# A change to a kernel

A Trainium2 kernel in Tile. Each change is traced through the code before it is run; then its result is given, and at the end why.

## The inputs

From the reference program:

~~~python
D_MODEL = 1024
BATCH = 1
SEQ = 256
DEPTH = 2
N_HEADS_MLA = 8
MLA_QK_NOPE = 64
MLA_QK_ROPE = 32
MLA_V = 64
MLA_Q_RANK = 768
MLA_KV_RANK = 256
MLA_QK = MLA_QK_NOPE + MLA_QK_ROPE
N_HEADS_SB = 8
SB_HEAD = 64
N_HEADS_MOBA = 8
MOBA_HEAD = 64
MOBA_BLOCK = 256
MOBA_TOPK = 3
MOBA_Q_CHUNK = 32
Q_BLOCK = 128
ROPE_THETA = 500000.0
PARTIAL_ROPE_DIM = MOBA_HEAD // 4
D_FF = 4 * D_MODEL
N_BRANCH = 3
EPS = 1e-6
NEG_INF = -1e30
W_MLA = N_HEADS_MLA * MLA_V
W_SB = N_HEADS_SB * SB_HEAD
W_MOBA = N_HEADS_MOBA * MOBA_HEAD
IN_SPLITS = (MLA_Q_RANK, MLA_KV_RANK, MLA_QK_ROPE, 3 * W_SB, 3 * W_MOBA, N_BRANCH * D_MODEL)
D_IN = sum(IN_SPLITS)
SPLIT_POINTS = [int(v) for v in np.cumsum(IN_SPLITS)[:-1]]
kernel_name = "hybrid_mla_stickbreak_moba_adaln"
_drawn_inputs = setup_inputs
def setup_inputs(seed: int = 0) -> dict:
    key = jax.random.key(seed)
    ks = jax.random.split(key, 24)
    f32 = jnp.float32
    def nrm(k, shape, fan_in):
        return jax.random.normal(k, shape, f32) * (fan_in ** -0.5)
    def gain(k, shape):
        return 1.0 + 0.02 * jax.random.normal(k, shape, f32)
    L = DEPTH
    return {
        "x": jax.random.normal(ks[0], (BATCH, SEQ, D_MODEL), f32),
        "c": jax.random.normal(ks[1], (BATCH, D_MODEL), f32),
        "positions": jnp.broadcast_to(jnp.arange(SEQ, dtype=jnp.int32)[None, :], (BATCH, SEQ)),
        "w_ada": nrm(ks[2], (L, D_MODEL, 6 * D_MODEL), D_MODEL),
        "b_ada": 0.02 * jax.random.normal(ks[3], (L, 6 * D_MODEL), f32),
        "norm1_g": gain(ks[4], (L, D_MODEL)),
        "norm2_g": gain(ks[5], (L, D_MODEL)),
        "w_in": nrm(ks[6], (L, D_MODEL, D_IN), D_MODEL),
        "q_norm_g": gain(ks[7], (L, MLA_Q_RANK)),
        "w_uq": nrm(ks[8], (L, MLA_Q_RANK, N_HEADS_MLA * MLA_QK), MLA_Q_RANK),
        "kv_norm_g": gain(ks[9], (L, MLA_KV_RANK)),
        "w_ukv": nrm(ks[10], (L, MLA_KV_RANK, N_HEADS_MLA * (MLA_QK_NOPE + MLA_V)), MLA_KV_RANK),
        "w_o_mla": nrm(ks[11], (L, W_MLA, D_MODEL), W_MLA),
        "w_o_sb": nrm(ks[12], (L, W_SB, D_MODEL), W_SB),
        "w_o_moba": nrm(ks[13], (L, W_MOBA, D_MODEL), W_MOBA),
        "w_out": nrm(ks[14], (L, D_MODEL, D_MODEL), D_MODEL),
        "w_ff1": nrm(ks[15], (L, D_MODEL, D_FF), D_MODEL),
        "w_ff2": nrm(ks[16], (L, D_FF, D_MODEL), D_FF),
        "final_norm_g": gain(ks[17], (D_MODEL,)),
    }
def setup_inputs(seed=0):
    import zlib
    import numpy as np
    out = dict(_drawn_inputs(seed))
    spreads = {}
    factors = {'norm1_g': 5.169, 'norm2_g': 2.8, 'q_norm_g': 8.0, 'kv_norm_g': 8.0, 'final_norm_g': 2.905}
    for name, (base, spread) in spreads.items():
        noise = np.random.default_rng([zlib.crc32(name.encode()), seed]).standard_normal(out[name].shape)
        drawn = base * np.exp(spread * noise) if base else spread * noise
        out[name] = __import__('jax').numpy.asarray(drawn.astype(out[name].dtype))
    for name, factor in factors.items():
        out[name] = (out[name] * factor).astype(out[name].dtype)
    return out
~~~

## The kernel

This version passes the check below.

~~~python
import math
from contextlib import ExitStack
import ml_dtypes
import numpy as np
import concourse.bass as bass
import concourse.tile as tile
from concourse import mybir
from concourse._compat import with_exitstack
F32 = mybir.dt.float32
F32R = mybir.dt.float32r
BF = mybir.dt.bfloat16
I32 = mybir.dt.int32
AF = mybir.ActivationFunctionType
OP = mybir.AluOpType
AX = mybir.AxisListType
L = 2
D = 1024
S = 256
KT = D // 128
EPS = 1e-6
NEG = -1e30
TWO_PI = 2.0 * math.pi
PI_SAFE = 3.1415925
MAGIC = 12582912.0
WS, WB, AHEAD = 3, 3, 2
SW = 4, 4
WARM = 20, 6, 12, 4
@with_exitstack
def trunk(ctx, tc, xT, cT, pos, inv, signs, masks, vecs, gfin, wada, win, wkpe, wuq, wukv, wo, wout, wff1, wff2, out):
    nc = tc.nc
    cpool = ctx.enter_context(tc.tile_pool(name="const", bufs=1))
    wpool = ctx.enter_context(tc.tile_pool(name="w", bufs=1))
    big = ctx.enter_context(tc.tile_pool(name="big", bufs=1))
    work = ctx.enter_context(tc.tile_pool(name="work", bufs=1))
    psum = ctx.enter_context(tc.tile_pool(name="psum", bufs=1, space=bass.MemoryType.PSUM))
    def mmps(name):
        return psum.tile([128, 2, 256], F32, name=name, tag="mm", bufs=3)
    def atps(name):
        return psum.tile([128, 2, 512], F32, name=name, tag="at", bufs=2)
    def msps(name):
        return psum.tile([128, 512], F32, name=name, tag="ms", bufs=1)
    def slot(name, dt=F32, shape=(128, 8, 256)):
        return big.tile(list(shape), dt, name=name, tag="slot", bufs=8)
    def t512(name, dt=F32):
        return work.tile([128, 2, 256], dt, name=name, tag="t512", bufs=4)
    def t768(name, dt=F32):
        return work.tile([128, 2, 384], dt, name=name, tag="t768", bufs=4)
    def t256(name):
        return work.tile([128, 256], F32, name=name, tag="t256", bufs=5)
    invs = cpool.tile([128, 2], F32, name="invs")
    x = cpool.tile([128, KT, S], F32, name="x")
    ct = cpool.tile([128, KT], F32, name="ct")
    cb = cpool.tile([128, D], F32, name="cb")
    vec = cpool.tile([128, L, 72], F32, name="vec")
    gf = cpool.tile([128, KT], F32, name="gf")
    posi = work.tile([128, S], I32, name="posi", tag="t256", bufs=5)
    msk = cpool.tile([128, 3, 128], BF, name="msk")
    ident_b, mask_sm, mask_sb = (msk[:, i, :] for i in range(3))
    csr = cpool.tile([128, 4, 128], F32R, name="csr")
    upper, rot_m, rot_b, neg_ones = (csr[:, i, :] for i in range(4))
    ident = cpool.tile([128, 128], F32, name="ident")
    minus = neg_ones.bitcast(F32)
    nc.sync.dma_start(ct, cT)
    nc.sync.dma_start(ident, signs[:, 3, :])
    def bc(ap):
        return ap[:, None, :].to_broadcast([128, 2, ap.shape[-1]])
    tab = cpool.tile([128, 4, S], F32, name="tab")
    cosm, cosb, sinm, sinb = (tab[:, i, :] for i in range(4))
    def table_angles():
        posf = t256("posf")
        nc.vector.tensor_copy(posf, posi)
        c1 = 6.28125
        c2 = np.array([TWO_PI - c1], np.float32).view(np.uint32)
        c2 = float((c2 & np.uint32(0xFFFFF000)).view(np.float32)[0])
        c3 = TWO_PI - c1 - c2
        ang = t512("ang")
        n = t512("turns")
        for i in range(2):
            nc.vector.tensor_scalar(ang[:, i, :], posf, invs[:, i:i + 1], None, op0=OP.mult)
        nc.vector.tensor_scalar(n, ang, 1.0 / TWO_PI, MAGIC, op0=OP.mult, op1=OP.add)
        nc.vector.tensor_scalar(n, n, MAGIC, None, op0=OP.subtract)
        for f in (c1, c2, c3):
            nc.vector.scalar_tensor_tensor(ang, n, -f, ang, op0=OP.mult, op1=OP.add)
        nc.vector.tensor_scalar(ang, ang, PI_SAFE, -PI_SAFE, op0=OP.min, op1=OP.max)
        return ang
    def tables(ang):
        nc.scalar.activation(tab[:, 0:2, :], ang, AF.Abs)
        nc.scalar.activation(tab[:, 2:4, :], ang, AF.Sin)
        nc.scalar.activation(tab[:, 0:2, :], tab[:, 0:2, :], AF.Sin, scale=-1.0, bias=quarter)
        nc.scalar.preload_act_table_set(joint)
    eps = cpool.tile([128, 1], F32, name="eps")
    nc.vector.memset(eps, EPS)
    quarter = cpool.tile([128, 1], F32, name="quarter")
    nc.vector.memset(quarter, math.pi / 2)
    joint = "natural_log_exp_and_others"
    tc.keep_in_program_order(nc.scalar.preload_act_table_set(joint))
    def sigmoid(dst, src, tmp):
        nc.scalar.activation(tmp, src, AF.Abs)
        nc.scalar.activation(tmp, tmp, AF.Exp, scale=-1.0)
        nc.scalar.activation(tmp, tmp, AF.Ln, bias=1.0)
        nc.vector.scalar_tensor_tensor(tmp, src, 0.0, tmp, op0=OP.min, op1=OP.subtract)
        nc.scalar.activation(dst, tmp, AF.Exp)
    tc.no_sync_barrier()
    class Job:
        def __init__(self, src, f, parts, raw=False):
            self.src, self.f, self.parts, self.raw = src, f, parts, raw
    jobs = []
    side = []
    state = {"dma": 0, "split": 0}
    PIECES = 4
    def fetch(i):
        job = jobs[i]
        job.ws = wpool.tile([128, 2048], F32, name="ws", tag="ws", bufs=WS)
        o = 0
        for src in (job.src if isinstance(job.src, list) else [job.src]):
            n = src.shape[-1]
            nc.sync.dma_start(job.ws[:, o:o + n], src)
            o += n
            yield
    def fetch_to(i):
        while state["dma"] <= min(i, len(jobs) - 1):
            for _ in fetch(state["dma"]):
                pass
            state["dma"] += 1
    def split_piece():
        i, pc = divmod(state["split"], PIECES)
        if i >= len(jobs):
            return
        job = jobs[i]
        if job.raw:
            state["split"] += PIECES
            return
        if pc == 0:
            job.wh = wpool.tile([128, 2048], F32R, name="wh", tag="wh", bufs=WB)
            job.wl = wpool.tile([128, 2048], F32R, name="wl", tag="wl", bufs=WB)
        n = job.f // PIECES
        a = slice(pc * n, pc * n + n)
        nc.scalar.activation(job.wh[:, a], job.ws[:, a], AF.Copy)
        nc.vector.tensor_sub(job.wl[:, a], job.ws[:, a], job.wh[:, a].bitcast(F32))
        state["split"] += 1
    def split_to(i, pc):
        while state["split"] < min(PIECES * i + pc, PIECES * len(jobs)):
            split_piece()
    def pump():
        for g in list(side[:2]):
            if g[1] > 0:
                g[1] -= 1
                continue
            try:
                g[1] = next(g[0])
            except StopIteration:
                side.remove(g)
    def drain():
        while side:
            pump()
    def spawn(g):
        side.append([g, 0])
    def run(i):
        job = jobs[i]
        fetch_to(i + WS - 1)
        n = len(job.parts)
        split_to(i, PIECES)
        for j, part in enumerate(job.parts):
            split_to(i + AHEAD, PIECES * j // n + 1)
            part(*((job.ws,) if job.raw else (job.wh, job.wl)))
            split_to(i + AHEAD, PIECES * (j + 1) // n)
            pump()
    def split(dh, dl, src):
        nc.scalar.activation(dh, src, AF.Copy)
        nc.vector.tensor_sub(dl, src, dh.bitcast(F32))
    mods = [cpool.tile([128, 48], F32, name=f"mod{l}") for l in range(L)]
    def ada(l, b, ws):
        for i in range(2):
            w = ws[:, i * D:i * D + D]
            nc.vector.scalar_tensor_tensor(w, w, 1.0, cb, op0=OP.mult, op1=OP.mult,
                                           accum_out=mods[l][:, 2 * b + i:2 * b + i + 1])
        s = slice(2 * b, 2 * b + 2)
        nc.vector.tensor_add(mods[l][:, s], mods[l][:, s], vec[:, l, s])
    def ada_jobs(l, chunk):
        for b in (2 * chunk, 2 * chunk + 1):
            pending.append(Job(wada[l, b], 2048, [lambda ws, b=b: ada(l, b, ws)], raw=True))
    pending = []
    every = {"n": 0, "k": 2}
    def add_job(job):
        jobs.append(job)
        every["n"] += 1
        if pending and every["n"] % every["k"] == 0:
            jobs.append(pending.pop(0))
    def flush():
        while pending:
            jobs.append(pending.pop(0))
    def col(l, sec, kt):
        return mods[l][:, sec * 8 + kt:sec * 8 + kt + 1]
    class Rms:
        def __init__(self, n):
            self.n, self.i, self.acc, self.late = n, 0, None, []
        def square(self, a, b, keep=False):
            sq = t512("sq")
            nc.scalar.activation(sq[:, 0, :], a, AF.Square)
            nc.scalar.activation(sq[:, 1, :], b, AF.Square)
            if keep:
                sq2 = t256("sqs")
                nc.vector.tensor_add(sq2, sq[:, 0, :], sq[:, 1, :])
                self.late.append(sq2)
            elif self.i == 0:
                self.acc = work.tile([128, S], F32, name="sacc", tag="rr", bufs=2)
                nc.vector.tensor_add(self.acc, sq[:, 0, :], sq[:, 1, :])
            else:
                nc.vector.tensor_add(sq[:, 0, :], sq[:, 0, :], sq[:, 1, :])
                nc.vector.tensor_add(self.acc, self.acc, sq[:, 0, :])
            self.i += 1
        def square_late(self, a):
            sq = t256("sql")
            nc.scalar.activation(sq, a, AF.Square)
            self.late.append(sq)
        def sum(self):
            self.ps = mmps("ssum")[:, 0, :]
            terms = ([self.acc] if self.acc is not None else []) + self.late
            for i, t in enumerate(terms):
                nc.tensor.matmul(self.ps, minus, t, start=i == 0, stop=i == len(terms) - 1)
        def root(self):
            v = t256("v")
            y = t256("y")
            nc.scalar.activation(y, self.ps, AF.Ln, scale=-1.0 / self.n, bias=eps)
            nc.vector.tensor_scalar(v, self.ps, -1.0 / self.n, EPS, op0=OP.mult, op1=OP.add)
            nc.scalar.activation(y, y, AF.Exp, scale=-0.5)
            nc.vector.tensor_mul(v, v, y)
            nc.vector.scalar_tensor_tensor(v, v, -0.5, y, op0=OP.mult, op1=OP.mult)
            r = work.tile([128, S], F32, name="rr", tag="rr", bufs=2)
            nc.vector.scalar_tensor_tensor(r, v, 1.5, y, op0=OP.add, op1=OP.mult)
            return r
    hh = cpool.tile([128, KT, S], F32R, name="hh")
    hl = cpool.tile([128, KT, S], F32R, name="hl")
    def x_pair(u):
        return x[:, 2 * u, :], x[:, 2 * u + 1, :]
    def gain(l, gofs, sc, ks=(0, KT), gs=None):
        if gs is None:
            gs = cpool.tile([128, KT], F32, name=f"gs{l}{sc}")
        a, b = ks
        nc.vector.scalar_tensor_tensor(gs[:, a:b], mods[l][:, sc * 8 + a:sc * 8 + b], 1.0,
                                       vec[:, l, gofs + a:gofs + b], op0=OP.add, op1=OP.mult)
        return gs
    def modulate(l, r, gs, sh, ks=range(KT)):
        ts = {}
        for k in list(ks) + [None]:
            if k is not None:
                ts[k] = t256("ht")
                nc.vector.scalar_tensor_tensor(ts[k], x[:, k, :], gs[:, k:k + 1], r, op0=OP.mult, op1=OP.mult)
                nc.scalar.activation(hh[:, k, :], ts[k], AF.Identity, bias=col(l, sh, k))
            if k is None or k > ks[0]:
                b = ks[-1] if k is None else k - 1
                nc.vector.scalar_tensor_tensor(hl[:, b, :], ts[b], col(l, sh, b), hh[:, b, :].bitcast(F32),
                                               op0=OP.add, op1=OP.subtract)
    def mm3(o, wh, wl, ah, al, first, last):
        nc.tensor.matmul(o, wh, ah, start=first, stop=False)
        nc.tensor.matmul(o, wh, al, start=False, stop=False)
        nc.tensor.matmul(o, wl, ah, start=False, stop=last)
    def half(ps, i, wh, wl, kts, ncol, c, ah, al):
        for k in range(kts):
            c0 = k * ncol + c
            mm3(ps[:, i, :], wh[:, c0:c0 + 128], wl[:, c0:c0 + 128], ah[:, k, :], al[:, k, :],
                k == 0, k == kts - 1)
    def job(src, f, kts, act, done, ncol=256, before=None, outer=False):
        cell = {}
        def part(j, i):
            def go(wh, wl):
                if i == 0:
                    if j == 0 and before:
                        before()
                    cell["ps"] = mmps("ps")
                ah, al = act()
                half(cell["ps"], i, wh, wl, kts, ncol, j * 256 + i * 128, ah, al)
                if i == 1:
                    done(cell["ps"], j)
            return go
        def both(wh, wl):
            ps = mmps("ps")
            ah, al = act()
            for k in range(kts):
                for i in range(2):
                    c = k * ncol + i * 128
                    for n, (w, a) in enumerate(((wh, ah), (wh, al), (wl, ah))):
                        nc.tensor.matmul(ps[:, i, :], w[:, c:c + 128], a[:, k, :],
                                         start=i == 0 and k == 0 and n == 0, stop=k == kts - 1 and n == 2,
                                         skip_group_check=True)
            done(ps, 0)
        if outer:
            add_job(Job(src, f, [both]))
            return
        add_job(Job(src, f, [part(j, i) for j in range(min(ncol, 512) // 256) for i in range(2)]))
    def v_job(src, cell, u, done=None):
        st = {}
        def part(t):
            def go(wh, wl):
                if t == 0:
                    if u == 0:
                        cell["v"] = work.tile([128, 2, 512], F32, name="v", tag="v", bufs=2)
                    st["ps"] = mmps("vps")
                ps = st["ps"]
                for k in range(KT):
                    s = slice(k * 256, k * 256 + 256)
                    mm3(ps[:, t, :], hh[:, k, t * 128:t * 128 + 128], hl[:, k, t * 128:t * 128 + 128],
                        wh[:, s], wl[:, s], k == 0, k == KT - 1)
                if t == 1:
                    nc.scalar.activation(cell["v"][:, :, u * 256:u * 256 + 256], ps, AF.Copy)
                    if done:
                        done()
            return go
        add_job(Job(src, 2048, [part(0), part(1)]))
    def v_part(ps, t, wh, wl, o, ks):
        for k in ks:
            s = slice(o, o + 256)
            o += 256
            for n, (a, w) in enumerate(((hh, wh), (hh, wl), (hl, wh))):
                nc.tensor.matmul(ps[:, t, :], a[:, k, t * 128:t * 128 + 128], w[:, s],
                                 start=t == 0 and k == 0 and n == 0,
                                 stop=k == KT - 1 and n == 2, skip_group_check=True)
    def first_jobs(qk_done, sbv, start):
        banks = {}
        def bank(u):
            if u not in banks:
                if u < 4:
                    t = atps("first")
                    for n in range(2):
                        banks[u + n] = t[:, n, :].rearrange("p (a b) -> p a b", b=256)
                else:
                    banks[u] = mmps("first")
            return banks[u]
        def part(u, i, o, q):
            def go(wh, wl):
                ps = bank(u)
                ks = range(2 * q, 2 * q + 2)
                if u < 4:
                    for k in ks:
                        c = o + (k - 2 * q) * 256 + i * 128
                        for n, (w, a) in enumerate(((wh, hh), (wh, hl), (wl, hh))):
                            nc.tensor.matmul(ps[:, i, :], w[:, c:c + 128], a[:, k, :],
                                             start=i == 0 and k == 0 and n == 0,
                                             stop=k == KT - 1 and n == 2, skip_group_check=True)
                    if q == 3 and i:
                        qk_done(u)(ps, 0)
                else:
                    v_part(ps, i, wh, wl, o, ks)
                    if q == 3 and i:
                        if u == 4:
                            sbv["v"] = work.tile([128, 2, 512], F32, name="v", tag="v", bufs=2)
                        nc.scalar.activation(sbv["v"][:, :, (u - 4) * 256:(u - 3) * 256], ps, AF.Copy)
                        if u == 5:
                            start()
            return go
        for q in range(4):
            for us in (range(4), range(4, 6)):
                jobs.append(Job([win[0, u][:, q * 512:q * 512 + 512] for u in us], 512 * len(us),
                                [part(u, i, 512 * (u - us[0]), q) for u in us for i in range(2)]))
    def av(pT, v, p, oh, ol):
        po = mmps("po")
        for h in range(2):
            d = slice(64 * h, 64 * h + 64)
            vc = slice(p * 128 + 64 * h, p * 128 + 64 * h + 64)
            nc.tensor.matmul(po[d, 0, :], v[:, 0, vc], pT[:, h, 0:256], start=True, stop=False,
                             tile_position=(0, 64 * h))
        for h in range(2):
            d = slice(64 * h, 64 * h + 64)
            vc = slice(p * 128 + 64 * h, p * 128 + 64 * h + 64)
            nc.tensor.matmul(po[d, 0, 128:256], v[:, 1, vc], pT[:, h, 256:384], start=False, stop=True,
                             tile_position=(0, 64 * h))
        split(oh[:, p, :], ol[:, p, :], po[:, 0, :])
    def masked(ps, cols, mask, stop):
        nc.tensor.matmul(ps[:, cols], ident_b, mask, start=False, stop=stop, skip_group_check=True)
    def sb_attn(qk, v, p, out):
        z = atps("z")
        for s in range(2):
            for h in range(2):
                d = slice(64 * h, 64 * h + 64)
                q, k = qk[d, 2 * p, :], qk[d, 2 * p + 1, :]
                if s == 0:
                    nc.tensor.matmul(z[:, h, 0:256], k[:, 0:128], q, start=True, stop=False, skip_group_check=True)
                else:
                    nc.tensor.matmul(z[:, h, 256:384], k[:, 128:256], q[:, 128:256], start=False, stop=False,
                                     skip_group_check=True)
        for h in range(2):
            for c in (0, 256):
                masked(z[:, h, :], slice(c, c + 128), mask_sb, True)
        l = t768("l")
        zv = z[:, :, 0:384]
        nc.scalar.activation(l, zv, AF.Abs)
        nc.scalar.activation(l, l, AF.Exp, scale=-1.0)
        nc.scalar.activation(l, l, AF.Ln, bias=1.0)
        nc.vector.scalar_tensor_tensor(l, zv, 0.0, l, op0=OP.max, op1=OP.add)
        lh, ll = t768("lh", F32R), t768("ll", F32R)
        split(lh, ll, l)
        yield 1
        for h in range(2):
            for o, n, w, c in ((0, 256, upper, 0), (128, 128, neg_ones, 256), (256, 128, upper, 256)):
                for t in (lh, ll):
                    nc.tensor.matmul(z[:, h, o:o + n], w, t[:, h, c:c + n], start=False, stop=t is ll,
                                     skip_group_check=True)
        a = t768("a")
        nc.scalar.activation(a, zv, AF.Exp)
        yield 0
        av(a, v, p, *out)
    def sm_attn(qs, ks, v, p, o, scale):
        s = atps("s")
        for h in range(2):
            nc.tensor.matmul(s[:, h, 0:128], qs[h][:, 0:128], ks[h][:, 0:128], start=True, stop=False,
                             skip_group_check=True)
        for h in range(2):
            nc.tensor.matmul(s[:, h, 128:384], qs[h][:, 128:256], ks[h], start=False, stop=False,
                             skip_group_check=True)
        for h in range(2):
            for c in (0, 256):
                masked(s[:, h, :], slice(c, c + 128), mask_sm, True)
        st = work.tile([128, 12], F32, name="st", tag="st", bufs=4)
        nc.vector.tensor_reduce(st[:, 0:2], s[:, :, 0:128], axis=AX.X, op=OP.max)
        nc.vector.tensor_reduce(st[:, 2:4], s[:, :, 128:384], axis=AX.X, op=OP.max)
        nc.vector.tensor_scalar(st[:, 4:8], st[:, 0:4], -scale, None, op0=OP.mult)
        e = t768("e")
        for i, (a, b) in enumerate(((0, 128), (128, 384))):
            for h in range(2):
                c = 2 * i + h
                nc.scalar.activation(e[:, h, a:b], s[:, h, a:b], AF.Exp, scale=scale,
                                     bias=st[:, 4 + c:5 + c], accum_out=st[:, 8 + c:9 + c])
        yield 0
        nc.vector.reciprocal(st[:, 0:4], st[:, 8:12])
        for i, (a, b) in enumerate(((0, 128), (128, 384))):
            for h in range(2):
                c = 2 * i + h
                nc.vector.tensor_scalar(e[:, h, a:b], e[:, h, a:b], st[:, c:c + 1], None, op0=OP.mult)
        yield 0
        pt = atps("pt")
        for h in range(2):
            nc.tensor.transpose(pt[:, h, 0:128], e[:, h, 0:128], ident)
            nc.tensor.transpose(pt[:, h, 128:256], e[:, h, 128:256], ident)
            nc.tensor.transpose(pt[:, h, 256:384], e[:, h, 256:384], ident)
        pT = t768("pT")
        nc.scalar.activation(pT, pt[:, :, 0:384], AF.Copy)
        yield 0
        av(pT, v, p, *o)
    def otile(name):
        t = slot(name, F32R)
        return t[:, 0:4, :], t[:, 4:8, :]
    def hact():
        return hh, hl
    def rope(ps, dst, n, rot, co, si, t1=None):
        raw, rl = t512("raw", F32R), t512("rl", F32R)
        split(raw[:, :n, :], rl[:, :n, :], ps[:, :n, :])
        if t1 is None:
            t1 = t512("t1")
        nc.vector.tensor_mul(t1[:, :n, :], ps[:, :n, :], co[:, None, :].to_broadcast([128, n, S]))
        yield 0
        rp = mmps("rp")
        nc.tensor.matmul(rp[:, :n, :], rot, raw[:, :n, :], start=True, stop=False)
        nc.tensor.matmul(rp[:, :n, :], rot, rl[:, :n, :], start=False, stop=True)
        t2 = t512("t2")
        nc.vector.tensor_mul(t2[:, :n, :], rp[:, :n, :], si[:, None, :].to_broadcast([128, n, S]))
        dst(t1, t2)
    def seam_warm(n):
        if n:
            ps = mmps("warm").rearrange("p a b -> p (a b)")[:, :384]
        for _ in range(n):
            nc.tensor.matmul(ps, ident_b, msk.rearrange("p a b -> p (a b)"), start=True, stop=True)
    def layer(l):
        T = {}
        mark = len(jobs)
        def sb_done(p):
            def done(ps, j):
                if p == 0:
                    T["sbqk"] = slot("sbqk")
                nc.scalar.activation(T["sbqk"][:, 2 * p, :], ps[:, 0, :], AF.Copy, scale=0.125)
                nc.vector.tensor_copy(T["sbqk"][:, 2 * p + 1, :], ps[:, 1, :])
            return done
        sbv, mbv = {}, {}
        def start_sb():
            T["osb"] = otile("osb")
            for p in range(4):
                spawn(sb_attn(T["sbqk"], sbv["v"], p, T["osb"]))
        if l == 0:
            first_jobs(sb_done, sbv, start_sb)
        else:
            for p in range(4):
                job(win[l, p], 2048, KT, hact, sb_done(p), outer=p == 0)
            v_job(win[l, 4], sbv, 0)
            v_job(win[l, 5], sbv, 1, start_sb)
        def mb_done(p):
            def done(ps, j):
                if p == 0:
                    T["mbqk"] = slot("mbqk")
                def fin(t1, t2):
                    nc.vector.tensor_add(t1, t1, t2)
                side.insert(0, [rope(ps, fin, 2, rot_b, cosb, sinb, T["mbqk"][:, 2 * p:2 * p + 2, :]), 0])
            return done
        for c in range(4, 10) if l == 0 else range(6, 12):
            ada_jobs(l, c)
        for p in range(4):
            job(win[l, 6 + p], 2048, KT, hact, mb_done(p))
        def start_mb():
            T["omb"] = otile("omb")
            for p in range(4):
                qs = [T["mbqk"][64 * h:64 * h + 64, 2 * p, :] for h in range(2)]
                ks = [T["mbqk"][64 * h:64 * h + 64, 2 * p + 1, :] for h in range(2)]
                spawn(sm_attn(qs, ks, mbv["v"], p, T["omb"], 0.125))
        v_job(win[l, 10], mbv, 0)
        v_job(win[l, 11], mbv, 1, start_mb)
        def lat_norm(k0, n, gofs):
            lat, lh, ll = T["lat"], T["lh"], T["ll"]
            q = Rms(n * 128)
            for u in range(n // 2):
                q.square(lat[:, k0 + 2 * u, :], lat[:, k0 + 2 * u + 1, :])
                yield 0
            q.sum()
            r = q.root()
            yield 0
            for k in range(n):
                t = t256("lt")
                nc.vector.scalar_tensor_tensor(t, lat[:, k0 + k, :], vec[:, l, gofs + k:gofs + k + 1], r,
                                               op0=OP.mult, op1=OP.mult)
                split(lh[:, k0 + k, :], ll[:, k0 + k, :], t)
                if k % 2:
                    yield 0
        def lat_done(u):
            def done(ps, j):
                if u == 0:
                    T["lat"] = slot("lat")
                    T["lh"] = slot("lath", F32R)
                    T["ll"] = slot("latl", F32R)
                nc.scalar.activation(T["lat"][:, 2 * u:2 * u + 2, :], ps, AF.Copy)
                if u == 0:
                    side.insert(0, [lat_norm(0, 2, 70), 0])
                if u == 3:
                    side.insert(0, [lat_norm(2, 6, 64), 0])
            return done
        for u in range(4):
            job(win[l, 12 + u], 2048, KT, hact, lat_done(u))
        def gate_done(b, u):
            def done(ps, j):
                if u == 0:
                    T["g", b] = slot("gate")
                g = T["g", b][:, 2 * u:2 * u + 2, :]
                sigmoid(g, ps, g)
            return done
        def gates(b):
            for u in range(4):
                job(win[l, 16 + 4 * b + u], 2048, KT, hact, gate_done(b, u))
        def oproj(b, key, mode):
            def done(u2):
                def d(ps, j):
                    if mode == 0 and u2 == 0 and j == 0:
                        T["m"] = slot("merged")
                    if mode == 2 and u2 == 0 and j == 0:
                        T["mh"], T["ml"] = slot("mh", F32R), slot("ml", F32R)
                    m, g = T["m"], T["g", b]
                    s = slice(4 * u2 + 2 * j, 4 * u2 + 2 * j + 2)
                    if mode == 0:
                        nc.vector.tensor_mul(m[:, s, :], g[:, s, :], ps)
                    else:
                        t = t512("otmp")
                        nc.vector.tensor_mul(t, g[:, s, :], ps)
                        nc.vector.tensor_add(m[:, s, :], m[:, s, :], t)
                    if mode == 2:
                        split(T["mh"][:, s, :], T["ml"][:, s, :], m[:, s, :])
                return d
            for u2 in range(2):
                job(wo[l, b, u2], 2048, 4, lambda: T[key], done(u2), ncol=512,
                    before=(drain if mode == 2 and u2 == 0 else None))
        cell = {}
        def kpe(wh, wl):
            T["km"] = slot("km")
            ps = mmps("kpe")
            half(ps, 0, wh, wl, KT, 128, 0, hh, hl)
            def fin(raw, t2):
                nc.vector.tensor_add(raw[:, 0, :], raw[:, 0, :], t2[:, 0, :])
                nc.vector.tensor_copy(T["km"][64:96, :, :], raw[64:96, 0:1, :].to_broadcast([32, 8, 256]))
            side.insert(0, [rope(ps, fin, 1, rot_m, cosm, sinm), 0])
        add_job(Job(wkpe[l], 1024, [kpe]))
        gates(1)
        nope_done = lambda key: lambda u: lambda ps, j: [
            nc.scalar.activation(T[key][0:64, 4 * (u + j) + 2 * i + h, :], ps[64 * h:64 * h + 64, i, :], AF.Copy)
            for i in range(2) for h in range(2)]
        kv = []
        def ukv(j, i):
            def go(wh, wl):
                if i == 0:
                    cell["kn"] = mmps("kn")
                half(cell["kn"], i, wh, wl, 2, 1024, j * 256 + i * 128, T["lh"], T["ll"])
                if i == 1:
                    nope_done("km")(0)(cell["kn"], j)
            return go
        def mla_v(t):
            def go(wh, wl):
                if t == 0:
                    cell["mv"] = work.tile([128, 2, 512], F32, name="mv", tag="v", bufs=2)
                ps = mmps("mvps")
                for k in range(2):
                    s = slice(k * 1024 + 512, k * 1024 + 1024)
                    mm3(ps, T["lh"][:, k, t * 128:t * 128 + 128], T["ll"][:, k, t * 128:t * 128 + 128],
                        wh[:, s], wl[:, s], k == 0, k == 1)
                nc.scalar.activation(cell["mv"][:, t, :], ps.rearrange("p a b -> p (a b)"), AF.Copy)
            return go
        add_job(Job(wukv[l], 2048, [ukv(0, 0), ukv(0, 1), ukv(1, 0), ukv(1, 1), mla_v(0), mla_v(1)]))
        def qlat():
            return T["lh"][:, 2:8, :], T["ll"][:, 2:8, :]
        def qpe_done(ps, j):
            T["qm"] = slot("qm")
            def fin(raw, t2):
                nc.vector.tensor_add(raw, raw, t2)
                for i in range(2):
                    for h in range(4):
                        nc.vector.tensor_copy(T["qm"][64:96, 4 * i + h, :], raw[32 * h:32 * h + 32, i, :])
            side.insert(0, [rope(ps, fin, 2, rot_m, cosm, sinm), 0])
        def start_mla():
            T["omla"] = otile("omla")
            for p in range(4):
                qs = [T["qm"][0:96, 2 * p + h, :] for h in range(2)]
                ks = [T["km"][0:96, 2 * p + h, :] for h in range(2)]
                spawn(sm_attn(qs, ks, cell["mv"], p, T["omla"], 1.0 / math.sqrt(96.0)))
        def qn_done(u):
            def done(ps, j):
                nope_done("qm")(u)(ps, j)
                if u == 1:
                    start_mla()
            return done
        job(wuq[l, 0], 1536, 6, qlat, qpe_done)
        for u in range(2):
            job(wuq[l, 1 + u], 1536, 6, qlat, qn_done(u))
        oproj(1, "osb", 0)
        gates(2)
        oproj(2, "omb", 1)
        gates(0)
        oproj(0, "omla", 2)
        rms = {}
        def x_one(k, ps, sec):
            nc.vector.scalar_tensor_tensor(x[:, k, :], ps, col(l, sec, k), x[:, k, :], op0=OP.mult, op1=OP.add)
        def final(k, sec):
            if l + 1 < L or sec == 2:
                return
            if k == 0:
                rms["xg"] = slot("xg")
            nc.gpsimd.tensor_scalar(rms["xg"][:, k, :], x[:, k, :], gf[:, k:k + 1], None, op0=OP.mult)
        def x_done(u, ps, sec):
            if u == 0:
                rms["q"] = Rms(D)
            for i in range(2):
                x_one(2 * u + i, ps[:, i, :], sec)
                final(2 * u + i, sec)
            rms["q"].square(*x_pair(u))
        def x_last(i, ps, sec):
            def go():
                x_one(6 + i, ps, sec)
                final(6 + i, sec)
                rms["q"].square_late(x[:, 6 + i, :])
            if i == 0:
                go()
            else:
                rms["last"] = go
        def wout_done(u):
            return lambda ps, j: x_done(u, ps, 2)
        def mact():
            return T["mh"], T["ml"]
        def wout_last(i):
            def go(wh, wl):
                ps = mmps("xl")
                half(ps, 0, wh, wl, KT, 256, i * 128, T["mh"], T["ml"])
                x_last(i, ps[:, 0, :], 2)
            return go
        for u in range(3):
            job(wout[l, u], 2048, KT, mact, wout_done(u))
        add_job(Job(wout[l, 3], 2048, [wout_last(0), wout_last(1)]))
        flush()
        def seam(then):
            def go():
                drain()
                tc.no_sync_barrier()
                with tc.manual_schedule():
                    gs = gain(l, 56, 4) if then == 2 else gain(l + 1, 48, 1) if then == 1 else None
                    rms["last"]()
                    if then:
                        seam_warm(SW[0])
                    rms["q"].sum()
                    if then:
                        seam_warm(SW[1])
                    r = rms["q"].root()
                    if then == 2:
                        modulate(l, r, gs, 3)
                    elif then == 1:
                        modulate(l + 1, r, gs, 0)
                    else:
                        for u in range(4):
                            o = t512("out")
                            nc.vector.tensor_mul(o, rms["xg"][:, 2 * u:2 * u + 2, :], bc(r))
                            nc.sync.dma_start(out[:, 2 * u:2 * u + 2, :], o)
                tc.no_sync_barrier()
            return go
        ff = {}
        def f1_done(g, u):
            def done(ps, j):
                if u == 0:
                    ff["h"], ff["l"] = slot("fh", F32R), slot("fl", F32R)
                r = t512("rl")
                nc.scalar.activation(r, ps, AF.Relu)
                s = slice(2 * u, 2 * u + 2)
                nc.scalar.activation(ff["h"][:, s, :], r, AF.Square)
                nc.vector.tensor_mul(r, r, r)
                nc.vector.tensor_sub(ff["l"][:, s, :], r, ff["h"][:, s, :].bitcast(F32))
            return done
        def f2(g, u, i):
            def go(wh, wl):
                if g == 0 and u == 0 and i == 0:
                    ff["acc"] = [atps(f"ff{n}") for n in range(2)]
                if u == 0 and i == 0:
                    ff["cur"] = ff["nh"], ff["nl"]
                fh, fl = ff["cur"]
                if g == 0 and u == 3 and i == 1:
                    ff["xl"] = msps("xl")[:, 0:256]
                own = u == 3 and i == 1
                o = ff["xl"] if own else ff["acc"][u // 2][:, u % 2, i * 256:i * 256 + 256]
                for k in range(KT):
                    c0 = k * 256 + i * 128
                    st = g == 0 and k == 0 and (i == 0 or own)
                    en = g == 3 and k == KT - 1
                    nc.tensor.matmul(o, wh[:, c0:c0 + 128], fh[:, k, :], start=st, stop=False, skip_group_check=True)
                    nc.tensor.matmul(o, wh[:, c0:c0 + 128], fl[:, k, :], start=False, stop=False,
                                     skip_group_check=True)
                    nc.tensor.matmul(o, wl[:, c0:c0 + 128], fh[:, k, :], start=False, stop=en, skip_group_check=True)
                if g == 3 and u == 3:
                    x_last(i, o, 5)
                elif g == 3 and i == 1:
                    x_done(u, ff["acc"][u // 2][:, u % 2, :].rearrange("p (a b) -> p a b", b=256), 5)
            return go
        def ff1(g):
            for u in range(4):
                job(wff1[l, 4 * g + u], 2048, KT, hact, f1_done(g, u), outer=g == 0 and u == 0)
        def ff2(g):
            for u in (0, 2, 1, 3):
                add_job(Job(wff2[l, 4 * g + u], 2048, [f2(g, u, 0), f2(g, u, 1)]))
        hook(len(jobs), seam(2))
        if l == 0:
            for l2, c in ((0, 10), (0, 11), (1, 0), (1, 1), (1, 2), (1, 3), (1, 4), (1, 5)):
                ada_jobs(l2, c)
        ff1(0)
        def latch():
            ff["nh"], ff["nl"] = ff["h"], ff["l"]
        hook(len(jobs), latch)
        ff1(1)
        ff2(0)
        hook(len(jobs), latch)
        ff1(2)
        ff2(1)
        hook(len(jobs), latch)
        ff1(3)
        ff2(2)
        hook(len(jobs), latch)
        ff2(3)
        flush()
        hook(len(jobs), seam(1 if l + 1 < L else 0))
    hooks = {}
    def hook(i, f):
        hooks.setdefault(i, []).append(f)
    for l in range(L):
        layer(l)
    with tc.manual_schedule():
        wsrc = csr[:, 0:2, :].bitcast(BF).rearrange("p a b -> p (a b)")
        nc.gpsimd.memset(wsrc, 0.0)
        neg = t256("neg")
        nc.gpsimd.memset(neg[:, :128], -1.0)
        nc.gpsimd.tensor_copy(neg_ones, neg[:, :128])
        first_ada = {}
        def ada_fetch(q):
            for b in (4 + q, q):
                t = slot("adaw").rearrange("p a b -> p (a b)")
                nc.sync.dma_start(t, wada[0, b])
                first_ada[b] = t
        for h in range(2):
            nc.sync.dma_start(x[:, 4 * h:4 * h + 4, :], xT[:, 4 * h:4 * h + 4, :])
        ada_fetch(0)
        nc.sync.dma_start(vec, vecs)
        fetch_to(1)
        nc.sync.dma_start(invs, inv)
        nc.sync.dma_start(posi, bass.AP(tensor=pos.tensor, offset=pos.offset, ap=[[0, 128], [1, S]]))
        ada_fetch(1)
        fetch_to(2)
        ada_fetch(2)
        wps = mmps("warm").rearrange("p a b -> p (a b)")
        def warm(n):
            for _ in range(n):
                nc.tensor.matmul(wps, wsrc[:, :128], wsrc, start=True, stop=True)
        warm(WARM[0])
        cd = cpool.tile([128, KT], F32, name="cd")
        nc.scalar.activation(cd, ct, AF.Exp, scale=-1.0)
        nc.vector.tensor_scalar(cd, cd, 1.0, None, op0=OP.add)
        nc.vector.reciprocal(cd, cd)
        nc.vector.tensor_mul(cd, cd, ct)
        diag = work.tile([128, KT, 128], F32, name="diag", tag="v", bufs=2)
        for k in range(KT):
            nc.vector.tensor_scalar(diag[:, k, :], ident, cd[:, k:k + 1], -1.0, op0=OP.mult, op1=OP.mult)
        cps = atps("cps")
        for h in range(2):
            nc.tensor.matmul(cps[:, h, :], minus, diag[:, 4 * h:4 * h + 4, :], start=True, stop=True)
        warm(WARM[1])
        rq = Rms(D)
        for u in range(4):
            rq.square(*x_pair(u), keep=True)
            if u in (0, 1):
                nc.scalar.activation(cb[:, 512 * u:512 * u + 512], cps[:, u, :], AF.Copy)
        rq.sum()
        warm(WARM[2])
        ada(0, 4, first_ada[4])
        r = rq.root()
        ada(0, 0, first_ada[0])
        nc.gpsimd.dma_start(csr[:, 0:3, :], signs[:, 0:3, :])
        def start_job(i):
            split_to(i, PIECES)
            for part in jobs[i].parts:
                part(jobs[i].wh, jobs[i].wl)
        gs0 = gain(0, 48, 1, (0, 2))
        for q in range(4):
            if q:
                ada(0, 4 + q, first_ada[4 + q])
                ada(0, q, first_ada[q])
                gain(0, 48, 1, (2 * q, 2 * q + 2), gs0)
            if q < 3:
                split_to(2 * q, 1)
            modulate(0, r, gs0, 0, range(2 * q, 2 * q + 2))
            if q < 3:
                start_job(2 * q)
                start_job(2 * q + 1)
                fetch_to(2 * q + 4)
                if q == 0:
                    ada_fetch(3)
                    nc.sync.dma_start(msk, masks)
                    nc.sync.dma_start(gf, gfin)
                    ang = table_angles()
                if q == 1:
                    tables(ang)
    tc.no_sync_barrier()
    for i in range(6, len(jobs)):
        for f in hooks.get(i, []):
            f()
        run(i)
    for f in hooks.get(len(jobs), []):
        f()
def constants():
    f = np.float32
    sg = np.zeros((128, 4, 128), f)
    mk = np.zeros((128, 3, 128), f)
    p = np.arange(128)
    q, k = p[:, None], p[None, :]
    sg[:, 0] = np.where(q >= k, -1.0, 0.0)
    for i, group, half in ((1, 32, 16), (2, 64, 8)):
        for g0 in range(0, 128, group):
            for j in range(half):
                sg[g0 + half + j, i, g0 + j] = -1.0
                sg[g0 + j, i, g0 + half + j] = 1.0
    sg[:, 3] = np.eye(128, dtype=f)
    mk[:, 0] = np.eye(128, dtype=f)
    mk[:, 1] = np.where(k <= q, 0.0, NEG)
    mk[:, 2] = np.where(q < k, 0.0, NEG)
    theta = f(500000.0)
    inv_m = theta ** (-np.arange(0, 32, 2, dtype=f) / f(32))
    inv_b = theta ** (-np.arange(0, 16, 2, dtype=f) / f(16))
    inv = np.stack([inv_m[p % 16], np.where(p % 64 < 16, inv_b[p % 8], f(0))], axis=1)
    return np.ascontiguousarray(inv, dtype=f), sg, mk.astype(ml_dtypes.bfloat16)
def pack(w, cols, kt=None):
    k, n = w.shape[-2:]
    w = w.reshape(w.shape[:-2] + (k // 128, 128, n // cols, cols))
    ax = list(range(w.ndim - 4))
    b = w.ndim - 4
    w = w.transpose(ax + [b + 2, b + 1, b, b + 3])
    return np.ascontiguousarray(w.reshape(w.shape[:-2] + (-1,)))
def columns(v):
    v = v.reshape(v.shape[:-1] + (-1, 128))
    return np.swapaxes(v, -1, -2)
def layout(i):
    a = {k: np.asarray(v) for k, v in i.items()}
    d = {}
    d["xT"] = np.ascontiguousarray(a["x"][0].T.reshape(KT, 128, S).transpose(1, 0, 2))
    d["cT"] = np.ascontiguousarray(columns(a["c"][0]))
    d["pos"] = np.ascontiguousarray(a["positions"])
    d["inv"], d["signs"], d["masks"] = constants()
    vec = np.concatenate([columns(a[n]) for n in ("b_ada", "norm1_g", "norm2_g", "q_norm_g", "kv_norm_g")], axis=-1)
    d["vecs"] = np.ascontiguousarray(vec.transpose(1, 0, 2))
    d["gfin"] = np.ascontiguousarray(columns(a["final_norm_g"]))
    w = a["w_ada"].reshape(L, D, 24, 2, 128).transpose(0, 2, 4, 3, 1)
    d["wada"] = np.ascontiguousarray(w.reshape(L, 24, 128, 2048))
    w = a["w_in"]
    ql, ckv, kpe, sb, mb, gt = np.split(w, [768, 1024, 1056, 2592, 4128], axis=-1)
    def heads(t):
        q, k, v = np.split(t, 3, axis=-1)
        qk = np.stack([q.reshape(L, D, 4, 128), k.reshape(L, D, 4, 128)], axis=3).reshape(L, D, 1024)
        return np.concatenate([qk, v], axis=-1)
    d["win"] = pack(np.concatenate([heads(sb), heads(mb), ckv, ql, gt], axis=-1), 256)
    d["wkpe"] = pack(np.concatenate([kpe] * 4, axis=-1), 128)[:, 0]
    uq = a["w_uq"].reshape(L, 768, 8, 96)
    d["wuq"] = pack(np.concatenate([uq[..., 64:].reshape(L, 768, 256), uq[..., :64].reshape(L, 768, 512)],
                                   axis=-1), 256)
    ukv = a["w_ukv"].reshape(L, 256, 8, 128)
    d["wukv"] = pack(np.concatenate([ukv[..., :64].reshape(L, 256, 512), ukv[..., 64:].reshape(L, 256, 512)],
                                    axis=-1), 1024)[:, 0]
    d["wo"] = pack(np.stack([a["w_o_mla"], a["w_o_sb"], a["w_o_moba"]], axis=1), 512)
    d["wout"] = pack(a["w_out"], 256)
    d["wff1"] = pack(a["w_ff1"], 256)
    w = a["w_ff2"].reshape(L, 4, 1024, 1024)
    d["wff2"] = np.ascontiguousarray(pack(w, 256).reshape(L, 16, 128, 2048))
    return d
NAMES = ["xT", "cT", "pos", "inv", "signs", "masks", "vecs", "gfin", "wada", "win", "wkpe", "wuq", "wukv", "wo", "wout",
         "wff1", "wff2"]
def kernel(**inputs):
    import concourse.bacc as bacc
    from concourse.bass_utils import run_bass_kernel_spmd
    d = layout(inputs)
    nc = bacc.Bacc("TRN2", target_bir_lowering=False, num_devices=1)
    args = [nc.dram_tensor(n, d[n].shape, mybir.dt.from_np(d[n].dtype), kind="ExternalInput").ap() for n in NAMES]
    o = nc.dram_tensor("outT", (128, KT, S), F32, kind="ExternalOutput").ap()
    with tile.TileContext(nc) as tc:
        trunk(tc, *args, o)
    r = run_bass_kernel_spmd(nc, [{n: d[n] for n in NAMES}], core_ids=[0])
    y = np.asarray(r.results[0]["outT"])
    return np.ascontiguousarray(y.transpose(1, 0, 2).reshape(D, S).T)[None]
~~~

## The check

Each version is built for the chip and then run in the instruction-level simulator with its race detector on. The run must end, and the outputs must be finite and agree with the reference within bounds. A version can fail by a data race, a semaphore race, a deadlock, NaN or inf, wrong values, a read of memory that it has not written, or a refusal by the build. The simulator fills memory that was never written with NaN and refuses most reads of bytes that still belong to an earlier tile. Tile gives a tile its slot at its first write; tiles of one tag take their slots in the order in which the code first writes them, while other ready work may be reordered; a deadlock over slots is found when the kernel is built.

## Change 1, to the kernel above

~~~diff
--- before.py
+++ after.py
@@ -24,7 +24,7 @@
 MAGIC = 12582912.0
 WS, WB, AHEAD = 3, 3, 2
 SW = 4, 4
-WARM = 20, 6, 12, 4
+WARM = 8, 4, 24
 @with_exitstack
 def trunk(ctx, tc, xT, cT, pos, inv, signs, masks, vecs, gfin, wada, win, wkpe, wuq, wukv, wo, wout, wff1, wff2, out):
     nc = tc.nc
@@ -68,20 +68,22 @@
     cosm, cosb, sinm, sinb = (tab[:, i, :] for i in range(4))
     def table_angles():
         posf = t256("posf")
-        nc.vector.tensor_copy(posf, posi)
+        eng = nc.gpsimd
+        angs = [t768("angs").rearrange("p a b -> p (a b)")[:, :512].rearrange("p (a b) -> p a b", b=S) for _ in range(3)]
+        eng.tensor_copy(posf, posi)
         c1 = 6.28125
         c2 = np.array([TWO_PI - c1], np.float32).view(np.uint32)
         c2 = float((c2 & np.uint32(0xFFFFF000)).view(np.float32)[0])
         c3 = TWO_PI - c1 - c2
-        ang = t512("ang")
-        n = t512("turns")
+        ang, n, t = angs
         for i in range(2):
-            nc.vector.tensor_scalar(ang[:, i, :], posf, invs[:, i:i + 1], None, op0=OP.mult)
-        nc.vector.tensor_scalar(n, ang, 1.0 / TWO_PI, MAGIC, op0=OP.mult, op1=OP.add)
-        nc.vector.tensor_scalar(n, n, MAGIC, None, op0=OP.subtract)
+            eng.tensor_scalar(ang[:, i, :], posf, invs[:, i:i + 1], None, op0=OP.mult)
+        eng.tensor_scalar(n, ang, 1.0 / TWO_PI, MAGIC, op0=OP.mult, op1=OP.add)
+        eng.tensor_scalar(n, n, MAGIC, None, op0=OP.subtract)
         for f in (c1, c2, c3):
-            nc.vector.scalar_tensor_tensor(ang, n, -f, ang, op0=OP.mult, op1=OP.add)
-        nc.vector.tensor_scalar(ang, ang, PI_SAFE, -PI_SAFE, op0=OP.min, op1=OP.max)
+            eng.tensor_scalar(t, n, f, None, op0=OP.mult)
+            eng.tensor_sub(ang, ang, t)
+        eng.tensor_scalar(ang, ang, PI_SAFE, -PI_SAFE, op0=OP.min, op1=OP.max)
         return ang
     def tables(ang):
         nc.scalar.activation(tab[:, 0:2, :], ang, AF.Abs)
@@ -199,9 +201,7 @@
             nc.scalar.activation(sq[:, 0, :], a, AF.Square)
             nc.scalar.activation(sq[:, 1, :], b, AF.Square)
             if keep:
-                sq2 = t256("sqs")
-                nc.vector.tensor_add(sq2, sq[:, 0, :], sq[:, 1, :])
-                self.late.append(sq2)
+                self.late += [sq[:, 0, :], sq[:, 1, :]]
             elif self.i == 0:
                 self.acc = work.tile([128, S], F32, name="sacc", tag="rr", bufs=2)
                 nc.vector.tensor_add(self.acc, sq[:, 0, :], sq[:, 1, :])
@@ -763,6 +763,7 @@
         neg = t256("neg")
         nc.gpsimd.memset(neg[:, :128], -1.0)
         nc.gpsimd.tensor_copy(neg_ones, neg[:, :128])
+        ang = table_angles()
         first_ada = {}
         def ada_fetch(q):
             for b in (4 + q, q):
@@ -828,8 +829,7 @@
                     ada_fetch(3)
                     nc.sync.dma_start(msk, masks)
                     nc.sync.dma_start(gf, gfin)
-                    ang = table_angles()
-                if q == 1:
+                if q == 2:
                     tables(ang)
     tc.no_sync_barrier()
     for i in range(6, len(jobs)):
~~~

### Trace

1. The diff, hunk by hunk.
- `WARM` becomes `8, 4, 24`: counts of warm-up matmuls into `wps` (tag `mm`).
- `table_angles`: every op moves from VectorE to GpSimd. `ang` and `n` leave tag `t512` for views of three `t768` tiles, with a new scratch `t`. The fused multiply-add becomes `tensor_scalar` plus `tensor_sub`.
- `Rms.square` with `keep=True`: the `sqs` tile (tag `t256`) and its add are removed. `late` now holds both halves of each `sq` (tag `t512`, 4 slots).
- `ang = table_angles()` is inserted right after `nc.gpsimd.tensor_copy(neg_ones, neg[:, :128])`. It reads `posi` and `invs`.
- The old call at `q == 0` is removed, and `tables(ang)` moves from `q == 1` to `q == 2`.

2. `WARM`. The uses are `warm(WARM[0])`, `warm(WARM[1])` and `warm(WARM[2])`. Index 3 is never read, so three entries suffice. Each matmul has `start=True, stop=True` into `wps`, which nothing reads.

3. Shapes in `table_angles`. A `t768` tile is [128, 2, 384] fp32. Flattened it has 768 columns, `[:, :512]` keeps 512, and `b=S` gives [128, 2, 256], the same shape as before. All operands (`posf`, `posi`, `invs`, `angs`) are SBUF tiles, so the Trainium skill's rule in "PSUM — Partial Sum Buffer" that GpSimd cannot touch PSUM is not met here. A GpSimd `tensor_scalar` with a per-partition pointer already appears in `final`. Whether the int32-to-fp32 `tensor_copy` and the two-op forms are accepted on GpSimd is not printed, and nothing is concluded from it.

4. GpSimd neighbours. Before the new block stand `memset(wsrc)`, `memset(neg[:, :128])` and the copy to `neg_ones`. After it comes `nc.gpsimd.dma_start(csr[:, 0:3, :], signs[:, 0:3, :])`. The Trainium skill, "GPSIMD Engine Reference", warns that consecutive instructions are no barrier between cores when one core reads partitions another wrote. Every op in the chain is elementwise on the same partition, so each core reads only its own 16 partitions.

5. Arithmetic. Previously `ang = n*(-f) + ang`, now `t = n*f` and `ang = ang - t`. The largest angle is position 255 with inv 1.0, so n is at most round(255/2π) = 41, six bits. `c1 = 6.28125` has 8 significant bits and `c2` is masked to 12, so both products are exact in fp32. `c3*41` is tiny, and its rounding is far below the final angle's resolution. Given correct inputs the angles match.

6. Who writes `posi` and `invs` before the moved read? The declarations are `posi = work.tile([128, S], I32, name="posi", tag="t256", bufs=5)` and `invs = cpool.tile([128, 2], F32, name="invs")`. Their only writers are `nc.sync.dma_start(invs, inv)` and `nc.sync.dma_start(posi, bass.AP(...))`. Code order inside the `manual_schedule` block after the change:
- three GpSimd ops on `wsrc`, `neg`, `neg_ones`;
- `ang = table_angles()`: `eng.tensor_copy(posf, posi)`, then `eng.tensor_scalar(ang[:, i, :], posf, invs[:, i:i + 1], ...)` for i = 0, 1;
- two `x` DMAs, `ada_fetch(0)`, the `vec` DMA, `fetch_to(1)`;
- only then the DMAs into `invs` and `posi`.
Earlier lines write only `ct`, `ident`, `eps` and `quarter`. `layer(l)` builds jobs and hooks and issues no instruction. In the passing version the call sat at `q == 0`, long after both DMAs.

7. Does anything make the copy wait for the later DMA? Tile takes dependencies from the access history in code order. At `eng.tensor_copy(posf, posi)` the history of `posi` is empty, so there is no read-after-write edge. The later DMA is a write after this read and, if anything, is held behind it. The same holds for `invs`. So the first instruction of `table_angles` reads 256 int32 per partition of a tile that no instruction has written. Since a tile gets its slot at its first write, `posi` has no written slot at that point either; `neg` and `posf` are the only `t256` tiles written. How the builder places such a read is not printed. The printed lines show a read of never-written memory on every schedule, for `posi` first and `invs` two instructions later.

8. Downstream of that read, should it be let through. NaN in `invs` makes `ang` NaN at the first multiply. `min`/`max` with `PI_SAFE` may or may not clamp it; the Trainium skill does not say. `tab` then holds NaN or wrong cos and sin, and `rope` carries it into MoBA and MLA q and k. Both outcomes come after the read in step 7.

9. `t512` slots with `keep=True`. The loop `for u in range(4)` allocates four `sq` tiles, u = 0 to 3, all live until `rq.sum()`. With `bufs=4` that fills the tag exactly. Is another `t512` tile live? `ang` and `turns` have moved to `t768`, and `ada`, `root` and `modulate` use none. The jobs at q = 0..2 run parts with no `done` call, since those need `q == 3`. The four tiles release after the sum's matmuls, and no cycle forms.

10. `rq.sum()`. `acc` is None, so `terms` has 8 entries of [128, 256] fp32. `start=i == 0, stop=i == len(terms) - 1` gives one group in `mmps("ssum")[:, 0, :]`, summing all 8 k-tiles against `minus`. Each half was written by its `Square`. In `mm`, `wps`, `ssum` and the two `first` banks for u = 4, 5 fit 3 slots once `wps` frees after `warm(WARM[2])`, an order the change leaves alone.

11. `t256` slots (5). Written in code order: `neg`, `posf`, `posi`, then `v`, `y`, then `ht` tiles. The four `sqs` tiles are gone, so pressure falls. `neg` and `posf` free early.

12. `t768` slots (4). Three are taken; `n` and `t` free after the last subtraction, `ang` after `tables(ang)` at `q == 2`. The next user is `sb_attn`, spawned in job 7 after the barrier. No shortage arises.

13. `tables(ang)` at `q == 2` lies inside `if q < 3`, so it still runs once. It ends with `preload_act_table_set(joint)`. Outside `tables`, `tab` is first read by `rope` in the MoBA jobs, later in code order, so it is written before use.

14. Weighing. Steps 2, 4, 5 and 9 to 13 close; step 3 leaves the GpSimd forms open. The certain fault is step 7: `eng.tensor_copy(posf, posi)` and the `invs` reads come before the only DMAs that fill those tiles, on every schedule. NaN or wrong rotary tables (step 8) would follow only later. A build-time stop over a tile read before it has a slot is possible but rests on unprinted builder behaviour. The forecast is a failure on a read of memory never written.

Verdict before the run: it reads memory that it has not written, or goes out of bounds (chance of passing: 3 in 100).

### Result

The version read memory that it had not written, or went out of bounds.

~~~text
RuntimeError: Attempt to read data for sbuf tensor posi_76 (id: 12) accessed memory that's uninitialized
~~~

## Trying a fix

Steps 6 and 7 found it: posi_76 in the message is the `posi` that `eng.tensor_copy(posf, posi)` reads before its DMA. The repair must put the call after both DMAs, `invs` included; moving the call alone leaves the input loads' order unchanged.

~~~diff
--- before.py
+++ after.py
@@ -764,5 +764,4 @@
         nc.gpsimd.memset(neg[:, :128], -1.0)
         nc.gpsimd.tensor_copy(neg_ones, neg[:, :128])
-        ang = table_angles()
         first_ada = {}
         def ada_fetch(q):
@@ -778,4 +777,5 @@
         nc.sync.dma_start(invs, inv)
         nc.sync.dma_start(posi, bass.AP(tensor=pos.tensor, offset=pos.offset, ap=[[0, 128], [1, S]]))
+        ang = table_angles()
         ada_fetch(1)
         fetch_to(2)
~~~

Both reads now follow their only writers in code order, so Tile makes GpSimd wait for the DMAs. The chain still precedes the `csr` load on GpSimd. Tag `t256` starts with `neg`, `posi`, `posf`, `v`, `y`, exactly five, and the first three release without waiting for a later tile. Four `sq` tiles fill `t512`, and three `t768` tiles fit four slots. The remaining risk is a GpSimd form or a fault that the first stop hid. Chance of passing: 90 in 100.

The patched version passed the check.

The run confirms that the moved call ends the refused read and that the check accepts the GpSimd chain; the patched version was not run on a chip. The patch cures the fault. It gives up the chain's place ahead of the input DMAs. Moving the `invs` and `posi` DMAs above the early call would also mend it. The forecast's "`v`, `y`" is false as an order of first writes: `root` writes `y` first.

## Why change 1 failed

The deciding rule: Tile draws dependencies in code order, so a read placed before its writer waits for nothing. The code shows the order; the message shows that the simulator refuses the unwritten bytes. In the passing kernel the call's place under `if q == 0`, after both DMAs, protected these reads.

A chip would be harmed too (not run): by the code, nothing holds the copy until the positions land, so stale SBUF bytes would feed `tab` and every `rope`.

The trace in hindsight. Steps 6 and 7 decided it. Step 4's "each core reads only its own 16 partitions" holds here, but its reason is incomplete: cores are counted from the operand's start partition, and here every operand starts at partition 0. The result settles step 14's doubt about a build-time stop: the build went through, and the simulator refused the read. The patched version keeps the GpSimd forms that step 3 left open, so the builder accepts them. It also removes step 7's second fault, `invs`, which no run reported. Step 8's NaN path was not run. Two slips did not affect the outcome: step 7 puts the `invs` read "two instructions later", but the first one is the instruction right after the copy, and step 11 lists `v` before `y`, but `root` writes `y` first.

To carry over. When a call is moved earlier in a Tile kernel, list every tile it reads and check that the DMA or instruction that fills each one still stands before the call in code order.
